# A change to a kernel

A Trainium2 kernel in raw Bass. Each change is traced through the code before it is run; then its result is given, and at the end why.

## The inputs

From the reference program:

~~~python
D_MODEL = 1024
BATCH = 1
SEQ = 256
DEPTH = 2
HEAD_DIM = 64
HEADS_A = 8
HEADS_B = 8
HEADS_C = 8
WIDTH = HEADS_A * HEAD_DIM
N_BRANCH = 3
ROPE_DIM = HEAD_DIM // 4
ROPE_THETA = 500000.0
MOBA_BLOCK = 256
MOBA_TOPK = 3
MOBA_Q_CHUNK = 32
IDX_HEADS = 8
IDX_DIM = 64
DSA_TOPK_MAX = 256
Q_BLOCK = 128
RMS_EPS = 1e-6
SECTION_SIZES = (
    WIDTH, WIDTH, WIDTH, WIDTH,
    WIDTH, WIDTH, WIDTH, WIDTH,
    WIDTH, WIDTH, WIDTH, WIDTH,
    IDX_HEADS * IDX_DIM, IDX_DIM, IDX_HEADS,
    HEADS_C,
    N_BRANCH * D_MODEL,
)
D_IN = sum(SECTION_SIZES)
SPLIT_POINTS = tuple(int(v) for v in np.cumsum(SECTION_SIZES)[:-1])
CTX_LEN = 256
GRID_W = 64
D_FF = 2816
N_MOD = 9
EPS = 1e-6
ROPE_BASE = 10000.0
MLA_HEADS = 8
MLA_NOPE = 64
MLA_ROPE = 32
MLA_V = 64
MLA_Q_LORA = 384
MLA_KV_LORA = 256
CONV_CH = 512
CONV_WIDTH = 31
GQA_HEADS = 8
GQA_KV_HEADS = 2
NA_HEADS = 8
WIN_H = 8
WIN_W = 16
EVEN_KV_COLS = MLA_KV_LORA + MLA_ROPE
EVEN_CONV_OFF = EVEN_KV_COLS + MLA_Q_LORA
def setup_inputs(seed=0):
    out = dict(first_inputs(seed))
    for name, value in second_inputs(seed + 1).items():
        if name != "x":
            out[name + "_2"] = value
    return out
def setup_inputs(seed=0):
    import zlib
    import numpy as np
    out = dict(_drawn_inputs(seed))
    spreads = {}
    factors = {'norm_gain': 3.953,
     'l0_mod_b_2': 3.499,
     'l0_ffn1_norm_2': 8.0,
     'l0_mix_norm_2': 8.0,
     'l0_mla_q_norm_2': 8.0,
     'l0_mla_w_uq_2': 3.094,
     'l0_mla_kv_norm_2': 8.0,
     'l0_mla_q_gain_2': 8.0,
     'l0_mla_k_gain_2': 8.0,
     'l0_conv_glu_b_2': 28.393,
     'l0_conv_dw_b_2': 27.893,
     'l0_conv_ln_g_2': 36.499,
     'l0_conv_ln_b_2': 41.616,
     'l0_ffn2_norm_2': 8.0,
     'l1_mod_b_2': 4.111,
     'l1_ffn1_norm_2': 8.0,
     'l1_mix_norm_2': 8.0,
     'l1_gqa_q_gain_2': 8.0,
     'l1_gqa_k_gain_2': 21.458,
     'l1_na_q_gain_2': 8.0,
     'l1_na_k_gain_2': 23.554,
     'l1_na_rpb_2': 64.0,
     'l1_ffn2_norm_2': 32.73}
    for name, (base, spread) in spreads.items():
        noise = np.random.default_rng([zlib.crc32(name.encode()), seed]).standard_normal(out[name].shape)
        drawn = base * np.exp(spread * noise) if base else spread * noise
        out[name] = __import__('jax').numpy.asarray(drawn.astype(out[name].dtype))
    for name, factor in factors.items():
        out[name] = (out[name] * factor).astype(out[name].dtype)
    return out
~~~

## The kernel

This version passes the check below. Parts that the changes do not touch are left out, as marked.

~~~python
from contextlib import ExitStack, contextmanager
import numpy as np
import concourse.bass as bass
from concourse import mybir
from concourse.alu_op_type import AluOpType as ALU
ACT = mybir.ActivationFunctionType
F32 = mybir.dt.float32
F32R = mybir.dt.float32r
AX_X = mybir.AxisListType.X
P = 128
D = 1024
KD = D // P
SEQ = 256
CTX = 256
TOK = SEQ + CTX
# ... lines 16 to 18 left out
WIDTH = HEADS * HD
KW = WIDTH // P
D_FF = 2816
KF = D_FF // P
KH = KF // 2
# ... lines 24 to 33 left out
SLOTS = 4
SLOT = KD * 256
BANKS = 8
ROTATING = 6
BANK = 512
PARTS = 4
# ... lines 40 to 55 left out
def fillers(nm):
# ... lines 57 to 60 left out
    if nm.startswith("b1"):
        l = int(nm[3])
        for j in range(12):
            out[j + 1].append(("merge", l, j))
    elif nm == "b2.0.att":
        for at, kind in ((1, "mean"), (2, "center"), (3, "square"), (4, "var"), (12, "root"), (13, "scale"), (14, "silu")):
            out[at].append((kind, 0, 0))
# ... lines 68 to 74 stand in the diff
            out[at].append(("split", 1, c))
    return out
def weight_plan():
    plan = []
# ... lines 79 to 92 left out
        for br in range(2):
# ... lines 94 to 96 left out
        for part in "qkvg":
# ... lines 98 to 100 left out
    for l in range(2):
# ... lines 102 to 116 left out
        fill(f"b2.{l}.att")
        plan += [(f"b2.{l}.out", 4, KD * 256)]
        if l == 0:
            mods("b2.0.n2")
        ffn(f"b2.{l}.ffn2")
# ... lines 122 to 128 stand in the diff
    for name, n in items:
        out[name] = (at, n)
        at += n
    return out, at
# ... lines 133 to 151 left out
    def __init__(self, before=None):
        self.before = before
# ... lines 154 to 160 left out
    def step(self, sem, label=None):
        n = self.count[sem.name] = self.count.get(sem.name, 0) + 1
        self.last = (sem.name, n, self.loop_name)
        for name in (label, self.next_label):
            if name is not None:
                assert name not in self.book.labels, name
                self.book.labels[name] = self.last
        self.next_label = None
        if self.loop_name is None:
            return n
        return self.turn * self.stride(self.loop_name, sem.name) + n
    def name_last(self, label):
        self.book.labels[label] = self.last
    def name_next(self, label):
        self.next_label = label
    def stride(self, loop, sem):
        return self.book.before.strides[loop, sem] if self.book.before else 1
    def at(self, label, shift=0, it=None):
        sem, n, loop = self.book.before.labels[label]
        if loop is None:
            return self.sems[sem], n
        stride = self.stride(loop, sem)
        if it is None and loop == self.loop_name:
            return self.sems[sem], self.turn * stride + (n + shift * stride)
        return self.sems[sem], n + (self.book.before.turns[loop] - 1 if it is None else it) * stride
    def new(self, label, shift=0, it=None):
        if self.book.before is None:
            return False
        sem, n, loop = self.book.before.labels[label]
        if self.loop_name is not None:
            return loop == self.loop_name or self.seen.get(sem, 0) < n
        value = self.at(label, shift, it)[1]
        if self.seen.get(sem, 0) >= value:
            return False
        self.seen[sem] = value
        return True
    @contextmanager
    def loop(self, engine, name, turns, first=0):
        before = dict(self.count)
# ... lines 200 to 210 left out
def program(nc, book, weights, d_const, d_param, d_x, d_ctx, d_bias, d_out):
    plan = weight_plan()
    stage_of, start = [], {}
# ... lines 214 to 217 left out
    chunks_of, piece_of, n_pieces = {}, {}, 0
# ... lines 219 to 223 left out
    with ExitStack() as ctx:
        def sb(name, shape):
            return ctx.enter_context(nc.sbuf_tensor(name, shape, F32))
        SLAB = 31880
        slab_at = (nc.sbuf_base + 63) // 64 * 64
# ... lines 229 to 235 left out
        h_hi, h_lo = (ffn_part(f"h_{n}", KD, TOK) for n in ("hi", "lo"))
        hidden_hi, hidden_lo = (ffn_part(f"hidden_{n}", KH, TOK) for n in ("hi", "lo"))
        w_hi, w_lo = (ffn_part(f"w_{n}", PARTS, KH * P) for n in ("hi", "lo"))
        ring_at = (nc.sbuf_base + 31) // 32 * 32
        wring = sb("wring", [P, SLOTS, SLOT])
        ring_lo = nc.alloc_sbuf_tensor_at("ring_lo", [P, SLOTS, SLOT], F32R, offset=ring_at)
# ... lines 242 to 253 left out
        AREAS = ((2 * KD * TOK, 2 * KD * TOK + 2 * KH * TOK), (2 * KD * TOK + 2 * KH * TOK + PARTS * KH * P, SLAB))
# ... lines 255 to 260 left out
        landed = [ctx.enter_context(nc.semaphore(f"weights_landed{i}")) for i in range(SLOTS)]
# ... lines 262 to 273 left out
        class Space:
            def __init__(self):
                self.at = [a for a, _ in AREAS]
            def take(self, *shape, area=0):
                n = int(np.prod(shape))
                v = slab[:, self.at[area]:self.at[area] + n]
                self.at[area] += n
                assert self.at[area] <= AREAS[area][1], (area, self.at)
                if len(shape) == 2:
                    v = v.rearrange("p (a b) -> p a b", a=shape[0])
                if len(shape) == 3:
                    v = v.rearrange("p (a b c) -> p a b c", a=shape[0], b=shape[1])
                return v
        def flat(v):
            return v.rearrange("p a b -> p (a b)")
        s1 = Space()
        qT = [s1.take(KW, SEQ) for _ in range(3)]
# ... lines 291 to 297 stand in the diff
        qiT = slab[:, probs_at:probs_at + KW * SEQ].rearrange("p (a b) -> p a b", a=KW)
        work = slab[:, probs_at + KW * SEQ:probs_at + KW * SEQ + 2 * BANK].rearrange("p (a b) -> p a b", a=2)
        more_gates = s1.take(4, SEQ, area=1)
# ... lines 301 to 306 stand in the diff
        fz = s1.take(4, 16, area=1)
        csT = s1.take(SEQ, area=1)
        cq = s1.take(QT, 8, area=1)
        top8 = s1.take(8, area=1)
# ... lines 311 to 347 left out
        def slot_of(c):
            return wring[:, c % SLOTS, :]
# ... lines 350 to 358 left out
        def units_of(kind):
            out = []
            if kind in ("moba", "dsa", "fox"):
                br = ("moba", "dsa", "fox").index(kind)
                for pair in range(4):
                    lanes = []
                    for half in range(2):
                        rows, hh = slice(HD * half, HD * half + HD), 2 * pair + half
                        lanes.append(dict(head=hh, rows=rows, mms=[
                            [(qT[br][rows, pair, 0:P], kT[br][rows, pair, 0:P])],
                            [(qT[br][rows, pair, P:SEQ], kT[br][rows, pair, :])]],
                            v=[vv[br][:, t, HD * hh:HD * hh + HD] for t in range(2)]))
# ... lines 371 to 377 stand in the diff
                return [(m_qn[rows, hh // 2, q], m_kn[rows, hh // 2, keys]),
                        (m_qr[a:a + 32, hh // 4, q], m_kr[a:a + 32, keys])]
            if kind == "mla_lat":
                for pair in range(4):
                    for q in range(QT):
                        out.append(dict(
# ... lines 384 to 388 left out
                            first=q == 0, last=q == 1, dst=(h_hi[:, pair, 0:SEQ], h_lo[:, pair, 0:SEQ]), gate=None))
            if kind == "mla_ctx":
                for pair in range(4):
                    out.append(dict(
# ... lines 393 to 398 left out
                        first=True, last=True, dst=(h_hi[:, pair, SEQ:TOK], h_lo[:, pair, SEQ:TOK]), gate=None))
            if kind in ("gqa", "na"):
                for j in range(4):
                    o = j + 4 * (kind == "na")
                    for q in range(QT):
# ... lines 404 to 411 left out
                        out.append(dict(
                            kind=kind, pair=j, q=q, lanes=lanes, blocks=[(0, TOK)], width=TOK,
                            av=[(i, slice(P * i, P * i + P), slice(P * q, P * q + P)) for i in range(4)],
                            first=q == 0, last=q == 1, dst=(h_hi[:, o, 0:SEQ], h_lo[:, o, 0:SEQ]), gate=None))
# ... lines 416 to 469 left out
        def piece_number(nm, half, i=0):
            return piece_of[start[f"{nm}_in0"][0]] + half * PIECES + i
        def tile_number(nm, half, t=0):
# ... lines 473 to 477 left out
        def raw_piece(c, i):
            if i < 2 * KH:
                return slot_of(c)[:, 0:KD * 256].rearrange("p (k n) -> p k n", n=256)[:, :, P * (i % 2):P * (i % 2) + P]
            return slot_of(c)[:, 0:KH * P].rearrange("p (k n) -> p k n", n=P)
        def part_piece(parts, q, i):
            n = KD if i < 2 * KH else KH
            return parts[:, q % PARTS, 0:n * P].rearrange("p (k n) -> p k n", n=P)
        def mixer_hi(q):
# ... lines 486 to 491 stand in the diff
            if nm in ("b1.0", "b1.1"):
# ... lines 493 to 499 stand in the diff
            E = Engine(book, sems)
            sp.dma_start(prm[:, :], d_param).then_inc(s_first, 16)
            sp.dma_start(cst[:, 0:EARLY], d_const[:, 0:EARLY]).then_inc(s_first, 16)
            for i in range(2):
                sp.dma_start(x[:, KH_X * i:KH_X * i + KH_X, 0:SEQ], d_x[:, KH_X * i:KH_X * i + KH_X, :]).then_inc(s_x, 16)
            for c, s in enumerate(stage_of):
                first = max(a for a in start[s] if a <= c)
# ... lines 507 to 512 left out
                if k >= lead + SLOTS:
                    if k > lead + SLOTS:
                        continue
                    with E.loop(sp, s, turns, first=1) as it:
                        for u in range(SLOTS):
                            if E.new(f"w{first + lead + u}", shift=-1):
                                sp.wait_ge(*E.at(f"w{first + lead + u}", shift=-1))
                            sp.dma_start(slot_of(first + lead + u)[:, 0:w],
                                         weights[s][bass.ds(it * SLOTS + (lead + u), 1), :, :].rearrange("a p w -> (a p) w"))\
                              .then_inc(landed[(first + lead + u) % SLOTS], 16)
# ... lines 523 to 527 left out
                sp.dma_start(slot_of(c)[:, 0:w], weights[s][base, :, :]).then_inc(landed[c % SLOTS], 16)
# ... lines 529 to 532 left out
                if s == "b2.1.in" and k == 4:
                    if E.new("b2.1.ffn1_out.x7"):
                        sp.wait_ge(*E.at("b2.1.ffn1_out.x7"))
                    for r in range(4):
                        for hh in range(HEADS):
                            q, part = divmod(r, 2)
# ... lines 539 to 546 left out
        def _(pe):
            E = Engine(book, sems)
            state = dict(c=0, bank=0, o=0, rotating=BANKS)
            occupant = {}
            def take(label, rotating=None, fixed=None):
                rotating = rotating or state["rotating"]
                b = state["bank"] % rotating if fixed is None else fixed
                if fixed is None:
                    state["bank"] = (b + 1) % rotating
                if b in occupant:
                    if E.new(occupant[b] + "'"):
                        pe.wait_ge(*E.at(occupant[b] + "'"))
                occupant[b] = label
                book.banks[label] = b
                return psum[:, b, :]
# ... lines 562 to 568 left out
            def features(nm, c, w, cols, rhs, N, tiles, first=0, rotating=None):
                per = BANK // N
                wv = w[:, 0:len(rhs) * cols].rearrange("p (k n) -> p k n", n=cols)
                for t in range(tiles):
                    if t % per == 0:
                        label = f"{nm}.{first + t // per}"
                        acc = take(label, rotating)
                    for k, (r, lab) in enumerate(rhs):
                        if t == 0 and lab:
                            if E.new(lab):
                                pe.wait_ge(*E.at(lab))
                        mm = product(acc[:, N * (t % per):N * (t % per) + N], wv[:, k, P * t:P * t + P], r, k, len(rhs))
                    if t % per == per - 1 or t == tiles - 1:
                        if t == tiles - 1 and c is not None:
                            E.name_next(f"w{c}")
                        mm.then_inc(projected, 1)
                        E.step(projected, label)
            def features3(nm, c, rhs, N, tiles, first=0, rotating=None, close=True):
                per = BANK // N
                lo = mixer_lo(c)
                for t in range(tiles):
                    q = piece_of[c] + t
                    if t % per == 0:
                        label = f"{nm}.{first + t // per}"
                        acc = take(label, rotating)
                    out = acc[:, N * (t % per):N * (t % per) + N]
                    pe.wait_ge(weights_split, q + 1)
                    for k, (r_hi, r_lo, ready) in enumerate(rhs):
                        if t == 0 and ready:
                            if E.new(ready):
                                pe.wait_ge(*E.at(ready))
                        nc.tensor.matmul(out, mixer_hi(q)[:, k, :], r_hi, start=(k == 0), stop=False)
                        nc.tensor.matmul(out, mixer_hi(q)[:, k, :], r_lo, start=False, stop=False)
                        mm = nc.tensor.matmul(out, lo[:, k, P * t:P * t + P], r_hi, start=False, stop=(k == len(rhs) - 1))
                    if t == tiles - 1 and close:
                        E.name_next(f"w{c}")
                    mm.then_inc(piece_multiplied, 1)
                    E.step(piece_multiplied, label if t % per == per - 1 or t == tiles - 1 else None)
            def tokens3(nm, c, lhs, halves, toks, first=0, close=True):
# ... lines 608 to 610 left out
                lo = mixer_lo(c)
                pe.wait_ge(weights_split, piece_of[c] + halves[-1] + 1)
                for i, t in enumerate(toks):
# ... lines 614 to 618 left out
                    last = close and i == len(toks) - 1
                    for k, (l_hi, l_lo, ready) in enumerate(lhs):
                        if ready:
                            if E.new(ready):
                                pe.wait_ge(*E.at(ready))
                        hi = w_hi[:, q % PARTS:q % PARTS + len(halves), P * k:P * k + P]
                        nc.tensor.matmul(out2, l_hi[:, P * t:P * t + P], hi, start=(k == 0), stop=False)
                        mm = nc.tensor.matmul(out2, l_lo[:, P * t:P * t + P], hi, start=False, stop=False)
                        if last and k == len(lhs) - 1 and len(halves) == 2:
                            mm.then_inc(piece_multiplied, 1)
# ... lines 629 to 631 left out
                    if last:
                        E.name_next(f"w{c}")
                        mm.then_inc(piece_multiplied, 1)
                        E.step(piece_multiplied, label)
# ... lines 636 to 641 stand in the diff
                wv = w[:, 0:len(lhs) * cols].rearrange("p (k n) -> p k n", n=cols)
                for t in range(ntok):
                    if t % per == 0:
                        label = f"{nm}.{first + t // per}"
# ... lines 646 to 835 left out
            def conv_sums(what):
                acc = take(f"b2.0.conv.{what}", ROTATING)
                for t in range(4):
                    ready = f"b2.0.conv.{'y' if what == 'mean' else 'sq'}{t}"
# ... lines 840 to 844 left out
            def conv_spread(what):
                acc = take(f"b2.0.conv.{what}", ROTATING)
                ready = "b2.0.conv.mean'" if what == "center" else "b2.0.conv.root"
# ... lines 848 to 892 left out
            def ffn(nm, nn, N):
# ... lines 894 to 930 left out
                for half in range(2):
# ... lines 932 to 957 left out
                    for o in range(KD):
# ... lines 959 to 963 left out
                        ready = [3 * (tile + k + 1) for k in range(KH)] if o == 0 else None
# ... lines 965 to 998 left out
            def rotate_pieces(nm):
                for H in head_norms(nm)[0]:
                    if H["rope"]:
                        N = H["rope"][2]
                        rotate(f"{H['name']}.r", H["view"][:, 0:N], "rot_pair", f"{H['name']}.n", N)
            pe.wait_ge(s_first, 32)
            for l in range(2):
# ... lines 1006 to 1009 left out
                def rotate_bank(br, i):
                    part, buf = (("q", qT[br]), ("k", kT[br]))[i // 2]
# ... lines 1012 to 1063 left out
                mm.then_inc(multiplied, 1)
                E.step(multiplied, f"{nm}.cs")
                branch_projections(2, "vg")
                attention(f"{nm}.att")
# ... lines 1068 to 1081 stand in the diff
            rhs = normed("b2.0.nm", TOK)
            state["rotating"] = 7
            for j in range(7):
                if j == 5:
# ... lines 1086 to 1096 left out
            def up_tile(label, view, wv, cols, rhs):
                acc = take(label)
                for k, (r, ready) in enumerate(rhs):
                    if E.new(ready):
                        pe.wait_ge(*E.at(ready))
# ... lines 1102 to 1139 left out
            for j in range(4):
                c, w = next_chunk()
                features3("b2.0.out", c, [(h_hi[:, k, :], h_lo[:, k, :], mixed_ready("b2.0", k)) for k in range(KD)],
                          TOK, 2, first=2 * j)
# ... lines 1144 to 1180 left out
            for j in range(4):
                c, w = next_chunk()
                features3("b2.1.out", c, [(h_hi[:, k, 0:SEQ], h_lo[:, k, 0:SEQ], mixed_ready("b2.1", k)) for k in range(KD)],
                          SEQ, 2, first=j)
# ... lines 1185 to 1188 left out
        def _(act):
# ... lines 1190 to 1195 left out
            def norm(nm, ahead=None):
                N = NORM_N[nm]
# ... lines 1198 to 1211 left out
            def context_squares():
                act.wait_ge(s_ctx, 16)
                for k in range(KD):
                    if k >= 4:
                        if E.new(f"context.c{k - 4}"):
                            act.wait_ge(*E.at(f"context.c{k - 4}"))
                    A(squares[:, k % 4, 0:CTX], x[:, k, SEQ:TOK], ACT.Square).then_inc(rooted, 1)
                    act.wait_ge(rooted, E.step(rooted, f"context.sq{k}"))
                A(rs[2 * GW:P, 0:P], bank("context.sum")[2 * GW:P, 0:P], ACT.Sqrt, scale=1.0 / D, bias=C("eps")[2 * GW:P, :]).then_inc(rooted, 1)
                act.wait_ge(rooted, E.step(rooted, "context.sum'"))
# ... lines 1222 to 1241 left out
                act.wait_ge(rooted, E.step(rooted, "joint.sum'"))
            def round_piece(c, i):
                q = piece_of[c] + i
# ... lines 1245 to 1250 stand in the diff
                    round_piece(c, i)
            def mixer_ahead(nm):
                return lambda i: round_piece(*piece_ahead(nm, i))
# ... lines 1254 to 1259 left out
            def modulate(nm, l, which, N, ahead):
# ... lines 1261 to 1265 left out
                for k in range(KD):
# ... lines 1267 to 1273 left out
                    A(h_hi[:, k, 0:N], squares[:, k % 4, 0:N], ACT.Copy).then_inc(shifted, 1)
                    act.wait_ge(shifted, E.step(shifted, f"{nm}.hi{k}"))
# ... lines 1276 to 1367 left out
            def ffn(nm, N, beside=None):
                def gate(half, i, turn=None):
# ... lines 1370 to 1436 left out
            for l in range(2):
# ... lines 1438 to 1466 left out
                for j in range(2):
                    lab = f"{nm}.qi{j}.0"
                    A(flat(qiT[:, 2 * j:2 * j + 2, :]), bank(lab), ACT.Copy).then_inc(copied, 1)
# ... lines 1470 to 1472 left out
                A(kiT, bank(lab, SEQ), ACT.Copy).then_inc(copied, 1)
                act.wait_ge(copied, E.step(copied, lab + "'"))
                lab = f"{nm}.wl.0"
                A(flat(wl), bank(lab, 32), ACT.Copy).then_inc(copied, 1)
# ... lines 1477 to 1484 left out
                for hh in range(HEADS):
                    if hh >= 2:
                        if E.new(f"{nm}.isc{hh - 2}"):
                            act.wait_ge(*E.at(f"{nm}.isc{hh - 2}"))
                    lab = f"{nm}.ix{hh}"
                    A(work[:, hh % 2, 0:CAUSAL], bank(lab, CAUSAL), ACT.Relu).then_inc(copied, 1)
# ... lines 1491 to 1497 stand in the diff
            ffn("b2.0.ffn1", TOK, "b2.0.n1")
            norm("b2.0.nm", mixer_ahead("b2.0.nm"))
            modulate("b2.0.nm", 0, 1, TOK, mixer_ahead("b2.0.nm"))
            rows_beside("b2.0.nm")
            projections = chunks_of["b2.0.in"]
            dst = [m_ckv[:, 0, :], m_ckv[:, 1, :], m_kr, m_cq[:, 0, :], m_cq[:, 1, :], m_cq[:, 2, :]]
            for i in range(6):
                lab = f"b2.0.in.{i}"
                A(dst[i], bank(lab), ACT.Copy).then_inc(copied, 1)
# ... lines 1507 to 1573 left out
            dst = [g_ck] + [g_nk[:, t, :] for t in range(4)]
# ... lines 1575 to 1648 left out
        def _(dve):
# ... lines 1650 to 1655 left out
            def norm(nm, gain=None, to=None, ahead=None, early=True):
                N = NORM_N[nm]
# ... lines 1658 to 1667 left out
            def joint_norm(nm, ahead):
# ... lines 1669 to 1692 left out
                for k in range(KD):
                    V.scalar_tensor_tensor(out=x[:, k, 0:SEQ], in0=x[:, k, 0:SEQ], scalar=R("final", k, 1), in1=scale,
                                           op0=ALU.mult, op1=ALU.mult).then_inc(normed, 1)
                    dve.wait_ge(normed, E.step(normed, "final.rs'" if k == KD - 1 else None))
            def scaled(nm, gain, to, ahead, early=True):
                N = NORM_N[nm]
                scale = psum[:, E.bank(f"{nm}.rs"), 0:N]
                for k in range(KD + 2):
# ... lines 1701 to 1703 left out
                    if k >= 2 and ahead:
                        plain = h_plain[:, k - 2, :] if gain is not None and to is None else squares[:, (k - 2) % 4, 0:N]
                        if E.new(f"{nm}.hi{k - 2}"):
                            dve.wait_ge(*E.at(f"{nm}.hi{k - 2}"))
                        V.tensor_tensor(h_lo[:, k - 2, 0:N], plain, h_hi[:, k - 2, 0:N].bitcast(F32), ALU.subtract).then_inc(normed, 1)
                        dve.wait_ge(normed, E.step(normed, f"{nm}.h{k - 2}"))
                    if k < KD:
                        if to == "joint":
                            V.scalar_tensor_tensor(out=squares[:, k % 4, 0:SEQ], in0=x[:, k, 0:SEQ], scalar=gain[:, k:k + 1],
                                                   in1=scale[:, 0:SEQ], op0=ALU.mult, op1=ALU.mult).then_inc(normed, 1)
                            E.step(normed)
                            V.tensor_tensor(squares[:, k % 4, SEQ:TOK], x[:, k, SEQ:TOK], scale[:, SEQ:TOK], ALU.mult).then_inc(normed, 1)
                            dve.wait_ge(normed, E.step(normed, f"{nm}.t{k}"))
                        elif gain is not None:
                            V.scalar_tensor_tensor(out=h_plain[:, k, :], in0=x[:, k, 0:N], scalar=gain[:, k:k + 1], in1=scale,
                                                   op0=ALU.mult, op1=ALU.mult).then_inc(normed, 1)
                            dve.wait_ge(normed, E.step(normed, f"{nm}.t{k}"))
                        else:
                            V.tensor_tensor(squares[:, k % 4, 0:N], x[:, k, 0:N], scale, ALU.mult).then_inc(normed, 1)
                            dve.wait_ge(normed, E.step(normed, f"{nm}.t{k}"))
                        if k == KD - 1:
# ... lines 1725 to 1730 stand in the diff
                E.step(weights_split)
            def split_chunk(c):
                for i in range(2):
                    split_piece(c, i)
# ... lines 1735 to 1744 left out
            def prepare(nm, l, which, gain):
                a = 24 * which + 8
                V.scalar_tensor_tensor(out=mscale[:, :, :].rearrange("p a b -> p (a b)"),
                                       in0=mods[:, l, a:a + 8, :].rearrange("p a b -> p (a b)"), scalar=1.0,
                                       in1=R(gain), op0=ALU.add, op1=ALU.mult).then_inc(scales_prepared, 1)
                dve.wait_ge(scales_prepared, E.step(scales_prepared, f"{nm}.mscale"))
            def rope(nm, view, cos, sin, lab, N):
# ... lines 1752 to 1755 left out
                V.tensor_tensor(b, b, sin, ALU.mult).then_inc(roped, 1)
                dve.wait_ge(roped, E.step(roped))
                V.tensor_tensor(view, view, cos, ALU.mult).then_inc(roped, 1)
# ... lines 1759 to 1761 left out
            def attention(nm):
# ... lines 1763 to 1765 left out
                for t in range(n + 3):
                    if t < n:
                        u = units[t]
                        G, st = len(u["blocks"]), stat[:, t % 4, :]
                        for i, lane in enumerate(u["lanes"]):
# ... lines 1771 to 1785 left out
                            if u["kind"] == "na":
                                V.tensor_tensor(S[:, 0:SEQ], S[:, 0:SEQ], g_bias[:, 2 * lane["head"] + u["q"], :], ALU.add).then_inc(probs_ready, 1)
                                dve.wait_ge(probs_ready, E.step(probs_ready))
                            for g, (a, w) in enumerate(u["blocks"]):
                                at = G * i + g
                                V.tensor_reduce(st[:, at:at + 1], S[:, a:a + w], AX_X, ALU.max, negate=True).then_inc(probs_ready, 1)
                                dve.wait_ge(probs_ready, E.step(probs_ready, f"{nm}.mx{t}.{i}" if g == G - 1 else None))
# ... lines 1793 to 1795 left out
                    if 1 <= t <= n:
# ... lines 1797 to 1801 left out
                        V.reciprocal(st[:, 8:8 + 2 * G], st[:, 4:4 + 2 * G]).then_inc(probs_ready, 1)
                        dve.wait_ge(probs_ready, E.step(probs_ready))
                        for i in range(2):
                            for g, (a, w) in enumerate(u["blocks"]):
                                pv, at = probs[:, v % 3, BANK * i + a:BANK * i + a + w], 8 + G * i + g
                                V.tensor_scalar(pv, pv, st[:, at:at + 1], None, ALU.mult).then_inc(probs_ready, 1)
                                dve.wait_ge(probs_ready, E.step(probs_ready, f"{nm}.p{v}.{i}" if g == G - 1 else None))
# ... lines 1809 to 1813 left out
                    if t >= 3:
                        v = t - 3
                        u = units[v]
                        if u["first"]:
                            state["ol"] = f"{nm}.O{v}"
# ... lines 1819 to 1831 stand in the diff
                i, k = divmod(n, TAPS)
                out = m_yc[:, i, :].rearrange("p (g s) -> p g s", g=2)
                src, wk = m_y[:, i, :, k:k + SEQ], R("dw_w", TAPS * i + k, 1)
                if k == 0:
                    V.tensor_scalar(out, src, wk, R("dw_b", i, 1), ALU.mult, ALU.add).then_inc(tap_added, 1)
# ... lines 1837 to 1840 left out
            def split_weights(nm, half, i, turn=None):
# ... lines 1842 to 1844 left out
                if turn is None:
                    dve.wait_ge(weights_rounded, q + 1)
                else:
                    dve.wait_ge(weights_rounded, turn * 8 + (q + 1))
                V.tensor_tensor(part_piece(w_lo, q, i), raw_piece(c, i), part_piece(w_hi, q, i).bitcast(F32),
                                ALU.subtract).then_inc(weights_split, 1)
                E.step(weights_split, f"w{c}" if i >= 2 * KH or i % 2 else None)
            def ffn(nm, l, N, which):
                a = 24 * which + 16
                V.tensor_scalar(mscale[:, :, :].rearrange("p a b -> p (a b)"),
                                mods[:, l, a:a + 8, :].rearrange("p a b -> p (a b)"), 0.5, None, ALU.mult).then_inc(scales_prepared, 1)
                dve.wait_ge(scales_prepared, E.step(scales_prepared))
                def hidden(half, i, turn=None):
# ... lines 1858 to 1861 left out
                    if turn is None:
                        dve.wait_ge(gated, m + 1)
                        dve.wait_ge(piece_multiplied, q + 1)
                        hi, lo = hidden_hi[:, t, 0:N], hidden_lo[:, t, 0:N]
                        ahead = 0
                    else:
                        dve.wait_ge(gated, turn * SLOTS + (m + 1))
                        dve.wait_ge(piece_multiplied, turn * 8 + (q + 1))
                        hi, lo = (v[:, bass.ds(turn * SLOTS + t, 1), 0:N].rearrange("p a b -> p (a b)")
# ... lines 1871 to 1948 left out
            for l in range(2):
# ... lines 1950 to 1952 left out
                def rope_bank(br, i):
                    part, buf = (("q", qT[br]), ("k", kT[br]))[i // 2]
# ... lines 1955 to 1991 left out
                for hh in range(HEADS):
# ... lines 1993 to 1996 left out
                    for q in range(QT):
# ... lines 1998 to 2000 left out
                        last = f"{nm}.isc{hh}" if q == 1 else None
# ... lines 2002 to 2019 left out
                V.tensor_scalar(dsa_mask, isc, TAKEN / 2, -BLOCKED, ALU.is_le, ALU.mult).then_inc(combined, 1)
# ... lines 2021 to 2027 left out
                for a in (0, HD):
                    V.tensor_scalar(csT[a:a + 8, :], b[a:a + 8, 0:SEQ], -1.0, None, ALU.mult).then_inc(combined, 1)
# ... lines 2030 to 2033 left out
                for n in range(3):
                    for j in range(2):
                        for i in range(2):
# ... lines 2037 to 2041 left out
                            mg, gt = merged[:, k:k + 2, :], gates((KD * n + k) // 2)
                            b = b.rearrange("p (a b) -> p a b", a=2)
                            V.scalar_tensor_tensor(out=mg if n == 0 else gt, in0=gt, scalar=1.0, in1=b,
                                                   op0=ALU.add, op1=ALU.mult).then_inc(combined, 1)
                            dve.wait_ge(combined, E.step(combined, lab + "'"))
# ... lines 2047 to 2052 stand in the diff
                    V.scalar_tensor_tensor(out=xv, in0=bank(lab).rearrange("p (a b) -> p a b", a=2), scalar=0.5, in1=xv,
                                           op0=ALU.mult, op1=ALU.add).then_inc(combined, 1)
# ... lines 2055 to 2060 stand in the diff
            ffn("b2.0.ffn1", 0, TOK, 0)
            add_mod_bias(0, 12, 24)
            prepare("b2.0.nm", 0, 1, "b2.0.mix_norm")
            norm("b2.0.nm", ahead=mixer_ahead("b2.0.nm"), early=False)
            projections = chunks_of["b2.0.in"]
# ... lines 2066 to 2069 left out
            def glu(t):
# ... lines 2071 to 2073 left out
                V.tensor_tensor(m_y[:, t, :, PAD:PAD + SEQ], m_ca[:, t, :].rearrange("p (g s) -> p g s", g=2),
                                m_gate[:, t, :].rearrange("p (g s) -> p g s", g=2), ALU.mult).then_inc(combined, 1)
                dve.wait_ge(combined, E.step(combined, f"b2.0.conv.glu{t}"))
            V.tensor_scalar(R("q_gain_n", 0, 2), R("q_gain_n", 0, 2), 96 ** -0.5, None, ALU.mult).then_inc(combined, 1)
# ... lines 2078 to 2157 left out
def chunked(w, cols):
    k, n = w.shape[0] // P, w.shape[1] // cols
    return np.ascontiguousarray(w.reshape(k, P, n, cols).transpose(2, 1, 0, 3)).reshape(n, P, k * cols)
# ... lines 2161 to 2208 left out
    return np.concatenate([out[n] for n in CONST], 1)
def lay_out(I):
    W = {}
    for l in range(2):
        w = I["w_in"][l]
        for br in range(3):
            for i, part in enumerate("qkvg"):
                a = WIDTH * (4 * br + i)
                W[f"b1.{l}.{part}{br}"] = chunked(w[:, a:a + WIDTH], 256)
        W[f"b1.{l}.qi"] = chunked(w[:, 6144:6656], 256)
# ... lines 2219 to 2225 stand in the diff
        for f in ("ffn1", "ffn2"):
            w2 = g(f + "_w_in").reshape(D, 2, KF, P).transpose(0, 2, 1, 3).reshape(D, 2 * D_FF)
            W[f"b2.{l}.{f}_in0"], W[f"b2.{l}.{f}_in1"] = np.split(chunked(w2, 256), 2)
            for half in range(2):
                W[f"b2.{l}.{f}_out{half}"] = chunked(g(f + "_w_out")[KH * P * half:KH * P * (half + 1)], P)
# ... lines 2231 to 2280 left out
def kernel(**inputs):
    import concourse.bacc as bacc
    from concourse.bass_utils import run_bass_kernel_spmd
    W, arrays = lay_out({n: np.asarray(v) for n, v in inputs.items()})
# ... lines 2285 to 2294 left out
~~~

## The check

Each version is built for the chip and then run in the instruction-level simulator with its race detector on. The run must end, and the outputs must be finite and agree with the reference within bounds. A version can fail by a data race, a semaphore race, a deadlock, NaN or inf, wrong values, a read of memory that it has not written, or a refusal by the build. The simulator fills memory that was never written with NaN and refuses most reads of bytes that still belong to an earlier tile.

## Change 1, to the kernel above

~~~diff
--- before.py
+++ after.py
@@ -68,7 +68,7 @@
         for at, c in ((12, 0), (13, 1)):
             out[at].append(("split", 0, c))
     if nm.startswith("b1"):
-        for c in range(1, 12):
+        for c in range(1, 14):
             out[c].append(("split", l, c))
     if nm == "b2.1.att":
         for at, c in ((2, 0), (4, 1)):
@@ -122,7 +122,7 @@
     return plan
 def split_stage(s):
     return ".ffn" in s or s in ("b2.0.in", "b2.0.out", "b2.1.in", "b2.1.out") or s[0:3] == "b1." and s[5:] in (
-        "merge",) + tuple(f"{part}{br}" for part in "qkvg" for br in range(3))
+        "merge", "branch", "out") + tuple(f"{part}{br}" for part in "qkvg" for br in range(3))
 LOOPED = {s: (n % SLOTS, n // SLOTS) for s, n, _ in weight_plan() if "_in" in s}
 def columns(items):
     at, out = 0, {}
@@ -291,7 +291,11 @@
         kT = [s1.take(KW, SEQ) for _ in range(3)]
         values_at = s1.at[0]
         vv = [s1.take(QT, WIDTH) for _ in range(3)]
-        gg = [s1.take(KW, SEQ, area=i // 2) for i in range(3)]
+        gates_at = []
+        gg = []
+        for i in range(3):
+            gates_at.append(s1.at[i // 2])
+            gg.append(s1.take(KW, SEQ, area=i // 2))
         probs_at = s1.at[1]
         probs1 = s1.take(3, 2 * BANK, area=1)
         probsT1 = flat(squares[:, :, :]).rearrange("p (a b) -> p a b", a=2)
@@ -301,6 +305,15 @@
         kiT = s1.take(SEQ, area=1)
         merged = slab[:, values_at:values_at + KD * SEQ].rearrange("p (a b) -> p a b", a=KD)
         oT = gg
+        def rounded(name, at, *shape):
+            return nc.alloc_sbuf_tensor_at(name, [P] + list(shape), F32R, offset=slab_at + 4 * at)
+        keys_at = AREAS[0][0] + 3 * KW * SEQ
+        heads_lo = [rounded(f"heads_lo{i}", at, KW, SEQ) for i, at in enumerate(gates_at)]
+        heads_hi2 = rounded("heads_hi2", keys_at + KW * SEQ, KW, SEQ)
+        merged_lo = rounded("merged_lo", values_at, KD, SEQ)
+        merged_hi = [rounded("merged_hi0", values_at + KD * SEQ, KW, SEQ), rounded("merged_hi1", keys_at + 2 * KW * SEQ, KW, SEQ)]
+        def heads_hi(br, pair):
+            return heads_hi2[:, pair, :] if br == 2 else h_hi[:, 4 * br + pair, SEQ:TOK]
         isc = s1.take(CAUSAL, area=1)
         dsa_mask = s1.take(CAUSAL, area=1)
         wl = s1.take(QT, 16, area=1)
@@ -371,7 +384,8 @@
                     out.append(dict(
                         kind=kind, lanes=lanes, blocks=[(0, P), (P, SEQ)], width=CAUSAL,
                         av=[(0, slice(0, SEQ), slice(0, SEQ)), (1, slice(SEQ, CAUSAL), slice(P, SEQ))],
-                        first=True, last=True, dst=oT[br][:, pair, :], gate=gg[br][:, pair, :]))
+                        first=True, last=True, dst=(oT[br][:, pair, :], heads_hi(br, pair), heads_lo[br][:, pair, :]),
+                        gate=gg[br][:, pair, :]))
             def mla_parts(hh, q, keys):
                 rows = slice(HD * (hh % 2), HD * (hh % 2) + HD)
                 a = 32 * (0, 2, 1, 3)[hh % 4]
@@ -486,6 +500,10 @@
             return w_hi[:, q % PARTS, 0:KD * P].rearrange("p (k n) -> p k n", n=P)
         def mixer_lo(c):
             return ring_lo[:, c % SLOTS, :].rearrange("p (k n) -> p k n", n=256)
+        def branch_part(c, i):
+            return slice(KW * 256 * i, KW * 256 * i + KW * 256)
+        def last_chunks(l):
+            return chunks_of[f"b1.{l}.branch"] + chunks_of[f"b1.{l}.out"]
         def branch_chunks(l):
             return [c for br in range(3) for part in "qkvg" for c in chunks_of[f"b1.{l}.{part}{br}"]] + chunks_of[f"b1.{l}.merge"]
         def piece_ahead(nm, i):
@@ -493,7 +511,7 @@
                 return branch_chunks(int(nm[3]))[i // 2], i % 2
             return chunks_of[nm.replace(".nm", ".in")][i // 2], i % 2
         def attended_split(nm, l, c):
-            return (chunks_of[f"b1.{l}.merge"] if nm.startswith("b1") else chunks_of[nm.replace("att", "out")])[c]
+            return (chunks_of[f"b1.{l}.merge"] + last_chunks(l)[0:2] if nm.startswith("b1") else chunks_of[nm.replace("att", "out")])[c]
         block = ctx.enter_context(nc.Block())
         @block.sync
         def _(sp):
@@ -636,6 +654,26 @@
                     elif i % per == per - 1 or i == len(toks) - 1:
                         mm.then_inc(projected, 1)
                         E.step(projected, label)
+            def branch_features(nm, c, rhs):
+                for i in range(2):
+                    q = piece_of[c] + i
+                    label = f"{nm}.{i}"
+                    acc = take(label)
+                    hi = w_hi[:, q % PARTS, 0:KW * 256].rearrange("p (k n) -> p k n", n=256)
+                    lo = ring_lo[:, c % SLOTS, branch_part(c, i)].rearrange("p (k n) -> p k n", n=256)
+                    pe.wait_ge(weights_split, q + 1)
+                    for t in range(2):
+                        out, cols = acc[:, SEQ * t:SEQ * t + SEQ], slice(P * t, P * t + P)
+                        for k, (r_hi, r_lo, ready) in enumerate(rhs):
+                            if E.new(ready):
+                                pe.wait_ge(*E.at(ready))
+                            nc.tensor.matmul(out, hi[:, k, cols], r_hi, start=(k == 0), stop=False)
+                            nc.tensor.matmul(out, hi[:, k, cols], r_lo, start=False, stop=False)
+                            mm = nc.tensor.matmul(out, lo[:, k, cols], r_hi, start=False, stop=(k == KW - 1))
+                    if i == 1:
+                        E.name_next(f"w{c}")
+                    mm.then_inc(piece_multiplied, 1)
+                    E.step(piece_multiplied, label)
             def tokens(nm, c, w, cols, a, b, lhs, ntok, first=0, close=True):
                 n = b - a
                 per = BANK // n
@@ -1068,14 +1106,15 @@
                 for n in range(3):
                     for j in range(2):
                         c, w = next_chunk()
-                        features(f"{nm}.y{n}{j}", c, w, 512, [(oT[n][:, k, :], f"{nm}.att.o{4 * n + k}") for k in range(KW)],
-                                 SEQ, 4)
+                        branch_features(f"{nm}.y{n}{j}", c, [(heads_hi(n, k), heads_lo[n][:, k, :], f"{nm}.att.o{4 * n + k}")
+                                                             for k in range(KW)])
                 for j in range(4):
                     c, w = next_chunk()
-                    if l == 1:
-                        for k in (2 * j, 2 * j + 1):
+                    if l == 1 and j < 2:
+                        for k in range(4 * j, 4 * j + 4):
                             context_sums(k)
-                    features(f"{nm}.out{j}", c, w, 256, [(merged[:, k, :], f"{nm}.mg{k // 2}") for k in range(KD)], SEQ, 2)
+                    features3(f"{nm}.out{j}", c, [(merged_hi[k // KW][:, k % KW, :], merged_lo[:, k, :], f"{nm}.ml{k // 2}")
+                                                  for k in range(KD)], SEQ, 2)
             joint_norm("b2.0.n1")
             ffn("b2.0.ffn1", "b2.0.n1", TOK)
             norm("b2.0.nm")
@@ -1245,6 +1284,9 @@
                 act.wait_ge(landed[c % SLOTS], 16 * (c // SLOTS + 1))
                 if q >= PARTS:
                     act.wait_ge(piece_multiplied, q - PARTS + 1)
+                if ".branch" in stage_of[c]:
+                    A(w_hi[:, q % PARTS, 0:KW * 256], slot_of(c)[:, branch_part(c, i)], ACT.Copy).then_inc(weights_rounded, 1)
+                    return
                 A(mixer_hi(q), slot_of(c).rearrange("p (k n) -> p k n", n=256)[:, :, P * i:P * i + P], ACT.Copy).then_inc(weights_rounded, 1)
             def round_chunk(c):
                 for i in range(2):
@@ -1491,7 +1533,20 @@
                     act.wait_ge(copied, E.step(copied, lab + "'"))
                 copy_branch(2, "kvg")
                 attention(f"{nm}.att")
-            context_squares()
+                last = last_chunks(l)
+                for m in range(2, 10):
+                    if 6 <= m:
+                        for n in ((0, 1), (2, 3), (), ())[m - 6]:
+                            if E.new(f"{nm}.mg{n}"):
+                                act.wait_ge(*E.at(f"{nm}.mg{n}"))
+                            A(merged_hi[n // 2][:, 2 * (n % 2):2 * (n % 2) + 2, :], merged[:, 2 * n:2 * n + 2, :], ACT.Copy).then_inc(copied, 1)
+                            act.wait_ge(copied, E.step(copied, f"{nm}.mh{n}"))
+                            if m < 8:
+                                round_piece(last[m], n % 2)
+                    if m == 8 and l == 1:
+                        context_squares()
+                    if not 6 <= m < 8:
+                        round_chunk(last[m])
             joint_norm(ffn_ahead("b2.0.ffn1"))
             modulate("b2.0.n1", 0, 0, TOK, ffn_ahead("b2.0.ffn1"))
             rows_beside("b2.0.n1")
@@ -1725,6 +1780,12 @@
                             E.name_last(f"{nm}.rs'")
             def split_piece(c, i):
                 q = piece_of[c] + i
+                if ".branch" in stage_of[c]:
+                    dve.wait_ge(weights_rounded, q + 1)
+                    V.tensor_tensor(ring_lo[:, c % SLOTS, branch_part(c, i)], slot_of(c)[:, branch_part(c, i)],
+                                    w_hi[:, q % PARTS, 0:KW * 256].bitcast(F32), ALU.subtract).then_inc(weights_split, 1)
+                    E.step(weights_split)
+                    return
                 raw = slot_of(c).rearrange("p (k n) -> p k n", n=256)[:, :, P * i:P * i + P]
                 dve.wait_ge(weights_rounded, q + 1)
                 V.tensor_tensor(mixer_lo(c)[:, :, P * i:P * i + P], raw, mixer_hi(q).bitcast(F32), ALU.subtract).then_inc(weights_split, 1)
@@ -1819,13 +1880,19 @@
                         if u["last"]:
                             o = bank(state["ol"], SEQ)
                             if u["gate"] is not None:
-                                V.tensor_tensor(u["dst"], o, u["gate"], ALU.mult).then_inc(probs_ready, 1)
+                                raw, hi, lo = u["dst"]
+                                V.tensor_tensor(raw, o, u["gate"], ALU.mult).then_inc(probs_ready, 1)
+                                dve.wait_ge(probs_ready, E.step(probs_ready, state["ol"] + "'"))
+                                V.tensor_copy(hi, raw).then_inc(probs_ready, 1)
+                                dve.wait_ge(probs_ready, E.step(probs_ready))
+                                V.tensor_tensor(lo, raw, hi.bitcast(F32), ALU.subtract).then_inc(probs_ready, 1)
+                                dve.wait_ge(probs_ready, E.step(probs_ready))
                             else:
                                 hi, lo = u["dst"]
                                 V.tensor_copy(hi, o).then_inc(probs_ready, 1)
                                 dve.wait_ge(probs_ready, E.step(probs_ready))
                                 V.tensor_tensor(lo, o, hi.bitcast(F32), ALU.subtract).then_inc(probs_ready, 1)
-                            dve.wait_ge(probs_ready, E.step(probs_ready, state["ol"] + "'"))
+                                dve.wait_ge(probs_ready, E.step(probs_ready, state["ol"] + "'"))
                             E.name_last(f"{nm}.o{v}")
             state = {}
             def tap(n):
@@ -2047,6 +2114,14 @@
                             if n:
                                 V.tensor_tensor(mg, mg, gt, ALU.add).then_inc(combined, 1)
                                 dve.wait_ge(combined, E.step(combined, f"{nm}.mg{k // 2}" if n == 2 else None))
+                            if n == 2:
+                                if E.new(f"{nm}.mh{k // 2}"):
+                                    dve.wait_ge(*E.at(f"{nm}.mh{k // 2}"))
+                                V.tensor_tensor(merged_lo[:, k:k + 2, :], mg, merged_hi[k // KW][:, k % KW:k % KW + 2, :].bitcast(F32),
+                                                ALU.subtract).then_inc(combined, 1)
+                                E.step(combined, f"{nm}.ml{k // 2}")
+                            if 2 * n + j < 6:
+                                split_piece(last_chunks(l)[2 * n + j + 2], i)
                 for j in range(4):
                     lab = f"{nm}.out{j}.0"
                     xv = x[:, 2 * j:2 * j + 2, 0:SEQ]
@@ -2055,6 +2130,8 @@
                     dve.wait_ge(combined, E.step(combined, lab + "'"))
                     for k in (2 * j, 2 * j + 1):
                         E.name_last(f"{nm}.out.x{k}")
+                    if j < 2:
+                        split_chunk(last_chunks(l)[8 + j])
             add_mod_bias(0, 0, 12)
             prepare("b2.0.n1", 0, 0, "b2.0.ffn1_norm")
             joint_norm("b2.0.n1", ffn_ahead("b2.0.ffn1"))
@@ -2219,7 +2296,8 @@
         ki = w[:, 6656:6720]
         W[f"b1.{l}.misc"] = chunked(np.concatenate([ki, ki, w[:, 6720:6736]], 1), 144)
         W[f"b1.{l}.merge"] = chunked(w[:, 6736:], 256)
-        W[f"b1.{l}.branch"] = np.concatenate([chunked(I["w_branch"][l, n], 512) for n in range(3)])
+        W[f"b1.{l}.branch"] = np.concatenate([chunked(I["w_branch"][l, n], 256) for n in range(3)]).reshape(6, 2, P, KW * 256)\
+            .transpose(0, 2, 1, 3).reshape(6, P, KW * 512)
         W[f"b1.{l}.out"] = chunked(I["w_out"][l], 256)
         g = lambda n: I[f"l{l}_{n}_2"]
         W[f"mod{l}"] = chunked(g("mod_w"), 256)
~~~

### Trace

1. The hunks, in order.
- `fillers`: for b1, `range(1, 14)` adds splits at slots 12 and 13.
- `split_stage`: b1 `branch` and `out` become split stages, so they get piece numbers.
- `gates_at` records the offsets of `gg`.
- New F32R overlays: `heads_lo`, `heads_hi2`, `merged_lo`, `merged_hi`; `heads_hi` also uses `h_hi[..., SEQ:TOK]`.
- The `dst` of gated attention becomes three views.
- `branch_part`, `last_chunks` and a longer `attended_split` list.
- PE: `branch_features`, `features3` for out, `context_sums` four at a time.
- ACT: branch form of `round_piece`, tail loop `m` 2..9, `context_squares` moved into it.
- DVE: branch form of `split_piece`, heads hi/lo, `ml`, splits in the combine and out loops.
- `lay_out`: branch weights re-chunked.

2. Weight layout. `w_branch[l, n]` is 512 x 1024; `chunked(…, 256)` gives 4 blocks [128, 1024], 12 over three branches. `reshape(6, 2, P, 1024).transpose(0, 2, 1, 3)` gives 6 chunks [128, 2048]. Chunk 2n+j, part i holds columns 512j+256i. `branch_part` takes 1024i..1024i+1024, and label `y{n}{j}.{i}` covers output tiles 4j+2i and 4j+2i+1. That is the old bank content. `w_hi` has 1408 floats a part, and 1024 are used. Consistent.

3. Piece counts. Does the parity of `q % PARTS` shift for the FFN code? Each layer adds 10 chunks of two pieces, 20 pieces, a multiple of 4; both add 40, also a multiple of 8. Slot parity stays. `branch_features` increments `piece_multiplied` once per i, `features3` once per tile; ACT and DVE each increment once per piece. `w{c}` is named on the last one, so the slot reload still follows its last reader.

4. Fillers. The list is merge[0..11] + last[0:2], so index 12 is last[0] and 13 is last[1]. b1 has 12 units and DVE runs t = 0..14, so 13 is reached there. The b2.0 table uses slot 14 for an ACT "silu", so slot 13 is within the table. Rounding last[1] waits for merge[11]'s pieces, multiplied at slot 12. No cycle.

5. Tail order. Could ACT, DVE and PE lock each other?
- First trip: ACT m=2 rounds last[2] piece 0 after last[0] piece 0 is multiplied (y00.0). DVE consumes y00.0, then splits last[2] piece 0. PE needs that split only at y10.0.
- Middle: n=2, j=0, i=0. DVE writes mg0; ACT waits mg0, writes mh0, rounds last[6] piece 0, which needs last[4] piece 0 multiplied, already true by y20.0. DVE waits mh0, writes ml0, splits last[6] piece 0. Mg1 follows with piece 1, mg2 and mg3 with last[7].
- Last: ACT rounds last[8] after out0, last[9] after out1. DVE splits them after combining out0 and out1. Closed.

6. Context for l == 1. ACT's squares k=4..7 wait for c0..c3. PE issues sums 0..3 before out0, sums 4..7 before out1. Out0 needs last[6], rounded before `context_squares`; out1 needs last[7], likewise. The final context sum therefore does not depend on last[8]. The `squares` overlay of `probsT1` is idle by then, since mg3 follows all heads. No deadlock.

7. Addresses, in floats. Area 0 is 8192..19456: qT 8192..11264, kT 11264..14336, vv 14336..17408, gg0 and gg1 17408..19456. gg2 starts area 1 at 25088. Then `heads_hi2` is 12288..13312 (kT1), `merged_hi1` 13312..14336 (kT2), `merged_hi0` 16384..17408 (vv2), `merged_lo` 14336..16384 (on `merged`). These four are disjoint.

8. Does `heads_hi2` kill dsa keys still in use? Its first write follows a fox output, unit 8. The dsa scores are units 4..7, earlier on PE; the Trainium skill's TensorE page says matmuls complete in program order, so O8's increment covers them. Closed for the keys.

9. Do merge gates live in kT1? `gates(...)` needs 24 tiles of 256 and `more_gates` holds 4. The definition of `gates` is left out. The printed lines neither place it in kT1 nor exclude it, nor place it in `h_hi`'s context columns. The question stays unresolved.

10. In-place steps. For a head: raw is written to `gg` and waited; hi is copied and waited; lo = raw - hi overwrites raw under its F32R name and is waited, then `.o{v}` is named. PE reads lo only after `.o`. The PSUM bank is released at `O'`, after its only reader. For merged: mg is waited, ACT reads it for mh, DVE waits mh and writes lo in place; PE waits `ml`. ACT's reading is finished by the mh label.

11. `merged_hi0` over vv2 and `merged_hi1` over kT2: first written after mg0 and mg2, both behind y2x, which waits on fox heads. So the last fox AV and score matmuls are complete. `heads_hi2` is still read by y21.1 when `merged_hi1` is written, but it is another range. Layer 1's rewrites of kT and vv follow PE banks issued after out3 of layer 0.

12. `h_hi[:, 0..7, 256:512]`: the b1 norms with N = 256 write `h_hi` in columns 0..255 and merge reads those; `h_plain`, which they also write, lies on columns 256..511, and its last readers, the qi, ki and wl products, come before the attention. The joint norm writes all 512 columns only after the y products were consumed. Operand legality: DVE writes F32R in SBUF and reads one PSUM input, which the Trainium skill's PSUM page allows.

13. Weighing. Piece counts, waits, layout and in-place order close. The riskiest new access is `heads_hi2` over kT1: the keys are closed by PE order and the O8 wait, the gates' placement is not visible. If gates shared it, one would overwrite the other, and the check would stop at a race or at a refused read. On the printed lines the version is forecast to pass.

Verdict before the run: it passes the check (chance of passing: 67 in 100).

### Result

The version passed the check. It also gave the right result on a Trainium2 chip.

## Why change 1 passed

A near version deadlocked:

~~~text
DeadlockException: Deadlock detected!
simulate(): machine quiescent with 35 timeline(s) still parked — deadlock:
  core 0 I-17469: parked on SemWait { wait: SyncWait { sync_type: semaphore, id: 104, ant_name: Some("piece_multiplied"), wait_mode: sem_ge_imm, wait_value: Some(177), wait_reg: None }, receive_overhead_ns: 8 }
  core 0 I-20105: parked on SemWait { wait: SyncWait { sync_type: semaphore, id: 109, ant_name: Some("ffn_added"), wait_mode: sem_ge_imm, wait_value: Some(32), wait_reg: None }, receive_overhead_ns: 35 }
[cut]
~~~

From that version to this one:

~~~diff
--- before.py
+++ after.py
@@ -1111,6 +1111,6 @@
                 for j in range(4):
                     c, w = next_chunk()
-                    if l == 1:
-                        for k in (2 * j, 2 * j + 1):
+                    if l == 1 and j < 2:
+                        for k in range(4 * j, 4 * j + 4):
                             context_sums(k)
                     features3(f"{nm}.out{j}", c, [(merged_hi[k // KW][:, k % KW, :], merged_lo[:, k, :], f"{nm}.ml{k // 2}")
@@ -1544,7 +1544,8 @@
                             if m < 8:
                                 round_piece(last[m], n % 2)
+                    if m == 8 and l == 1:
+                        context_squares()
                     if not 6 <= m < 8:
                         round_chunk(last[m])
-            context_squares()
             joint_norm(ffn_ahead("b2.0.ffn1"))
             modulate("b2.0.n1", 0, 0, TOK, ffn_ahead("b2.0.ffn1"))
~~~

The fragile place is the layer 1 tail, where ACT both rounds the out weights and makes the context squares. By `act.wait_ge(piece_multiplied, q - PARTS + 1)`, rounding `last[8]` piece 0 needs out0's first piece multiplied. PE issues context sums before out0, and these need the squares.

The near version called `context_squares()` after the whole rounding loop. ACT waited for out0, while PE waited for squares that ACT had not reached. The message fits: a b1 layer has 24 + 12 + 10 = 46 split chunks, 92 pieces, so `last[8]` piece 0 in layer 1 is q = 92 + 72 + 16 = 180, and the wait is for 177. The message names no engine, so the match is by count. That the `ffn_added` wait for 32 is only downstream is likely.

This version calls the squares at `if m == 8 and l == 1:`, before `round_chunk(last[8])`. `context_squares` itself ends by reading the bank `context.sum`, so all eight sums must be issued before out2. `if l == 1 and j < 2:` with `range(4 * j, 4 * j + 4)` puts sums 4..7 before out1, whose weights `last[7]` are already rounded. Moving only the squares would still close a cycle through sums 6 and 7 before out3 (not run). The rule comes from the code.

The trace in hindsight. Step 6 decided it, with step 5: it showed that out0 and out1 use weights rounded before the squares, and that the final context sum does not depend on `last[8]`. That is the cycle the near version ran into. 

Step 9 left the placement of `gates` open; the pass and the right chip result settle that no harmful overlap showed. Step 11 on layer 1's rewrites of kT and vv, and step 12 on the columns the b1 norms write, rested partly on left-out lines. Step 13 ranked `heads_hi2` over kT1 as the riskiest access, while the near run broke at the order closed in step 6.

To carry over. When weight rounding with a wait on earlier multiplies is added to an engine that also feeds those multiplies' queue with other data, list both engines' orders and check that nothing queued ahead of the awaited multiply needs work placed after the wait. Check the final read inside the moved helper as well as its first one.
